# A change to a kernel

A Trainium2 kernel in Tile for eight cores. Each change is traced through the code before it is run; then its result is given, and at the end why.

## The inputs

From the reference program:

~~~python
D_MODEL = 1024
BATCH = 1
SEQ = 512
DEPTH = 2
N_MIXERS = 4
EXPAND = 2
D_INNER = EXPAND * D_MODEL
NORM_EPS = 1e-6
ROPE_THETA = 10000.0
Q_BLOCK = 128
A_HEADS = 16
A_HEAD_DIM = D_INNER // A_HEADS
A_IDX_HEADS = 16
A_IDX_DIM = 64
A_TOPK_MAX = 256
A_SPLITS = (A_HEADS * A_HEAD_DIM, A_HEAD_DIM, A_HEAD_DIM, A_IDX_HEADS * A_IDX_DIM, A_IDX_DIM, A_IDX_HEADS, D_INNER)
B_HEADS = 16
B_HEAD_DIM = D_INNER // B_HEADS
B_CONFIGS = ((128, 1), (512, 4), (2048, 16))
C_HEADS = 8
C_QK_DIM = D_MODEL // C_HEADS
C_V_DIM = D_INNER // C_HEADS
C_CHUNK = 128
C_SPLITS = (C_HEADS * C_QK_DIM, C_HEADS * C_QK_DIM, D_INNER, D_INNER)
D_HEADS = 16
D_K_DIM = D_INNER // D_HEADS
D_V_DIM = D_INNER // D_HEADS
D_CHUNK = 64
kernel_name = "hybrid_dsa_dilated_retnet_hgrn2_trunk"
_drawn_inputs = setup_float32
def setup_float32(seed: int = 0) -> dict:
    key = jax.random.key(0)
    ks = jax.random.split(key, 13)
    a_cols = sum(A_SPLITS)
    c_cols = sum(C_SPLITS)
    na, nb_, nc, nd = (_n_layers_of(m) for m in range(N_MIXERS))
    def w(k, shape, fan_in):
        return jax.random.normal(k, shape, jnp.float32) * (fan_in ** -0.5)
    return {
        "x": jax.random.normal(ks[0], (BATCH, SEQ, D_MODEL), jnp.float32),
        "norm_g": 1.0 + 0.02 * jax.random.normal(ks[1], (DEPTH, D_MODEL), jnp.float32),
        "final_g": 1.0 + 0.02 * jax.random.normal(ks[2], (D_MODEL,), jnp.float32),
        "a_w_in": w(ks[3], (na, D_MODEL, a_cols), D_MODEL),
        "a_w_out": w(ks[4], (na, D_INNER, D_MODEL), D_INNER),
        "b_w_in": w(ks[5], (nb_, D_MODEL, 4 * D_INNER), D_MODEL),
        "b_w_out": w(ks[6], (nb_, D_INNER, D_MODEL), D_INNER),
        "c_w_in": w(ks[7], (nc, D_MODEL, c_cols), D_MODEL),
        "c_w_out": w(ks[8], (nc, D_INNER, D_MODEL), D_INNER),
        "d_w_in": w(ks[9], (nd, D_MODEL, 4 * D_INNER), D_MODEL),
        "d_w_out": w(ks[10], (nd, D_INNER, D_MODEL), D_INNER),
        "hgrn_lb_logits": 0.5 * jax.random.normal(ks[11], (DEPTH, D_INNER), jnp.float32),
    }
def setup_float32(seed=0):
    import zlib
    import numpy as np
    out = dict(_drawn_inputs(seed))
    spreads = {}
    factors = {'norm_g': 4.63, 'final_g': 2.786}
    for name, (base, spread) in spreads.items():
        noise = np.random.default_rng([zlib.crc32(name.encode()), seed]).standard_normal(out[name].shape)
        drawn = base * np.exp(spread * noise) if base else spread * noise
        out[name] = __import__('jax').numpy.asarray(drawn.astype(out[name].dtype))
    for name, factor in factors.items():
        out[name] = (out[name] * factor).astype(out[name].dtype)
    return out
def setup_inputs():
    return {k: jnp.asarray(v).astype(jnp.bfloat16) for k, v in setup_float32(0).items()}
~~~

## The kernel

This version passes the check below. Parts that the changes do not touch are left out, as marked.

~~~python
import numpy as np
import ml_dtypes
import concourse.bass as bass
from concourse import mybir
from concourse.libnrt import ArmIdentity
from concourse.kernels.custom_comms.operand import get_peer_info
F32 = mybir.dt.float32
F16 = mybir.dt.float16
BF = mybir.dt.bfloat16
ALU = mybir.AluOpType
ACT = mybir.ActivationFunctionType
AX = mybir.AxisListType
G = [list(range(8))]
ET = mybir.EngineType
ENG = {ET.PE, ET.Activation, ET.DVE, ET.Pool}
NR = 5
WS = 1024.0
def input_shard_spec():
    return {}
def _tables():
    f = (10000.0 ** (-np.arange(0, 128, 2) / 128.0)).astype(np.float32)
    t = np.arange(512).astype(np.float32)
# ... lines 23 to 54 left out
    for p in range(128):
        j = p % 32
        iqrot[p, 0] = ci[tn, j]
        iqrot[p, 1] = -si[tn, j] if p < 64 else si[tn, j]
    rot1 = np.zeros((128, 2, 512), np.float16)
    for p in range(128):
        rot1[p, 0] = c[tk, p % 64]
        rot1[p, 1] = s[tk, p % 64]
    b1 = np.zeros((128, 512), np.float16)
    tau = tk[:128]
    for blk in range(4):
        d = 128 * (3 - blk) + tau[:, None] - tau[None, :]
        m = (d >= 0) * ((d <= 128).astype(int) + (d % 4 == 0) + (d % 16 == 0))
        v = np.where(m > 0, np.log(np.maximum(m, 1)), -60000.0)
        b1[:, blk * 128:(blk + 1) * 128] = -v
    misc = np.zeros((128, 776), np.float32)
    for b in range(4):
        for r in range(8):
            for il in range(16):
                p = r * 16 + il
                misc[16 * b + il, b * 128 + p] = 1.0
                misc[p, 512 + b * 64 + 16 * b + il] = 1.0
                misc[p, 768 + r] = 1.0
    bf = ml_dtypes.bfloat16
    return dict(own=own, qrot=qrot, cm=cm.astype(bf), iqrot=iqrot, rot1=rot1, b1=b1, misc=misc.astype(bf), ident=np.eye(128).astype(bf))
def kernel(tc, ins, outs):
    nc = tc.nc
    V, S, P, T, Q = nc.vector, nc.scalar, nc.gpsimd, nc.tensor, nc.sync
    tb = {k: nc.inline_tensor(v, name="tb_" + k) for k, v in _tables().items()}
    x = ins["x"][0]
    aw = ins["a_w_in"][0].rearrange("(k p) c -> p k c", p=128)
    awo = ins["a_w_out"][0].rearrange("(h p) c -> p h c", p=128)
    bw = ins["b_w_in"][0].rearrange("(k p) (g c) -> p k g c", p=128, g=4)
    bwo = ins["b_w_out"][0].rearrange("(h p) c -> p h c", p=128)
    out = outs[0][0]
    with tc.sbuf_pool(name="sb", bufs=1) as sb, tc.sbuf_pool(name="wk", bufs=2) as wk, \
            tc.psum_pool(name="ps", bufs=6) as ps, tc.psum_pool(name="pacc", bufs=2) as pacc:
        def bank(shape=(128, 512), dt=F32, name="p"):
            return ps.tile(list(shape), dt, tag="p", name=name)
        def abank(shape=(128, 512), dt=F32, name="o"):
            return pacc.tile(list(shape), dt, tag="o", name=name)
        share = {"fa0": "xin", "fa1": "xin1x", "wikf": "sz1x", "q1": "wq", "q2": "wz", "sz1": "zz", "th": "iqrot", "hgd0": "sqj", "hgd1": "wiqf",
                 "sz": "xT", "Sr": "iqd", "Sl": "xin", "hgF": "iqb", "h2s": "hs", "Sm": "iqa", "Sa": "iqb", "below": "iqb", "r1": "sz1x", "rz": "iqr", "fo": "xo",
                 "cs": "qd", "vT1": "qst", "v1": "zd", "htok": "wq", "h2": "zz", "zh": "iqa", "th1": "sz1x", "poz": "iqr", "qh10": "kall", "pTa": "xin1", "pTb": "wkv",
                 "m0": "wik", "m1": "wikh", "m2": "wikl", "xg": "xoh", "e00": "xoh", "e01": "iqh", "e10": "iql", "e11": "vall",
                 "qh00": "W2", "qh11": "kc", "oz10": "mb", "oz11": "cm",
                 "self_": "wiq", "qsw": "iqr", "iqp": "wiqh", "iqsw": "xin", "qr": "wiql", "oz": "wiq", "b1": "zst"}
        def st(shape, dt, name):
            return sb.tile(list(shape), dt, name=name, tag=share.get(name, name))
        def gate(tile_ap, dep_ap):
            P.tensor_copy(tile_ap, dep_ap)
        idb = st([128, 128], BF, "idb")
        xo = st([64, 1024], BF, "xo")
        own = st([64, 244], F32, "own")
        gT = st([128, 16], BF, "gT")
        xT = st([128, 8, 512], BF, "xT")
        xoT = st([128, 8, 64], BF, "xoT")
        wkv = st([128, 8, 256], BF, "wkv")
        wik = st([128, 8, 80], BF, "wik")
        wiq = st([128, 8, 128], BF, "wiq")
        iqrot = st([128, 2, 512], F32, "iqrot")
        qrot = st([128, 2, 64], F32, "qrot")
        misc = st([128, 776], BF, "misc")
        cm = st([64, 512], BF, "cm")
        wq = st([128, 8, 256], BF, "wq")
        wz = st([128, 8, 256], BF, "wz")
        S.dma_start_transpose(out=gT[:].unsqueeze(1), in_=ins["norm_g"][:, :].rearrange("l (k p) -> (l k) p", p=128))
        pid = Q.partition_id()
        own_x = x.rearrange("(i c) d -> c i d", c=8)[bass.ds(pid, 1), :, :].rearrange("c i d -> (c i) d")
        Q.dma_start(out=wiq[:], in_=aw[:, :, bass.ds(pid * 128 + 2304, 128)])
        Q.dma_start(out=xo[:], in_=own_x)
        Q.dma_start(out=idb[:], in_=tb["ident"][:, :])
        Q.dma_start_transpose(out=xT[:, 0:4, :], in_=x[:, 0:512])
        Q.dma_start_transpose(out=xT[:, 4:8, :], in_=x[:, 512:1024])
        Q.dma_start(out=wik[:], in_=aw[:, :, 3328:3408])
        Q.dma_start(out=iqrot[:], in_=tb["iqrot"][:, :, :])
        Q.dma_start(out=own[:], in_=tb["own"][bass.ds(pid, 1), :, :].rearrange("c i d -> (c i) d"))
        Q.dma_start(out=misc[:], in_=tb["misc"][:, :])
        Q.dma_start(out=qrot[:], in_=tb["qrot"][bass.ds(pid, 1), :, :, :].rearrange("c p a i -> (c p) a i"))
        Q.dma_start(out=wkv[:], in_=aw[:, :, 2048:2304])
        id16 = st([128, 128], F16, "id16")
        idf = st([64, 64], F32, "idf")
        onesb = st([128, 128], BF, "onesb")
        ones16 = st([128, 128], F16, "ones16")
        onesf = st([128, 128], F32, "onesf")
        mhalf = st([128, 1], F32, "mhalf")
        wrm = st([128, 512], F16, "wrm")
        def warm(n):
            pw = bank()
            for _ in range(n):
                T.matmul(pw[:], ones16[:], wrm[:], start=True, stop=True)
        sq = st([64, 1024], F32, "sqj")
        ssq = st([64, 1], F32, "ssq")
        ms = st([64, 1], F32, "ms")
        rst = st([64, 1], F32, "rst")
        xoh = st([128, 8, 64], F16, "xoh")
        wg = st([128, 2, 8, 256], F16, "xh")
        gf = st([128, 2, 8], F32, "gf")
        gs = st([128, 8], F32, "gs")
        wiqh = st([128, 8, 128], F16, "wiqh")
        wiql = st([128, 8, 128], F16, "wiql")
        wiqf = st([128, 8, 128], F32, "wiqf")
        wikf = st([128, 8, 80], F32, "wikf")
        wikh = st([128, 8, 80], F16, "wikh")
        wikl = st([128, 8, 80], F16, "wikl")
        with tc.manual_schedule(engines=ENG | {ET.SP}):
            P.memset(ones16[:], 1.0)
            P.memset(wrm[:], 0.0)
            P.memset(mhalf[:], -0.5)
            P.memset(onesf[:], 1.0)
            P.memset(onesb[:], 1.0)
            warm(11)
            pxo = bank([128, 8, 64], BF)
            for k in range(8):
                T.transpose(pxo[:, k, :], xo[:, k * 128:(k + 1) * 128], idb[0:64, 0:64])
            warm(3)
            V.tensor_copy(gf[:].rearrange("p l k -> p (l k)"), gT[:])
            V.tensor_scalar(gs[:], gf[:, 0, :], WS, None, ALU.mult)
            hf = (slice(0, 4), slice(4, 8))
            for e in hf:
                for t in range(2):
                    V.tensor_tensor(wiqf[:, e, :].rearrange("p k (t h j) -> p k t h j", t=2, h=2)[:, :, t, :, :],
                                    wiq[:, e, :].rearrange("p k (h t j) -> p k t h j", h=2, t=2)[:, :, t, :, :],
                                    gs[:, e].unsqueeze(2).unsqueeze(3).to_broadcast([128, 4, 2, 32]), ALU.mult)
                S.copy(wiqh[:, e, :], wiqf[:, e, :])
            S.copy(xoT[:], pxo[:])
            S.activation(sq[:], xo[:], ACT.Square, accum_out=ssq[:])
            for e in hf:
                V.tensor_tensor(wiql[:, e, :], wiqf[:, e, :], wiqh[:, e, :], ALU.subtract)
            V.tensor_scalar(ms[:], ssq[:], 1.0 / 1024, 1e-6, ALU.mult, ALU.add)
            P.tensor_copy(idf[:], idb[0:64, 0:64])
            P.tensor_copy(id16[:], idb[:])
            P.tensor_tensor(rst[:], ms[:], mhalf[0:64, :], ALU.pow)
            V.tensor_tensor(wikf[:], wik[:], gs[:].unsqueeze(2).to_broadcast([128, 8, 80]), ALU.mult)
            V.tensor_copy(wikh[:], wikf[:])
            V.tensor_tensor(wikl[:], wikf[:], wikh[:], ALU.subtract)
            P.tensor_tensor(xoh[:], xoT[:], gf[:, 0, :].unsqueeze(2).to_broadcast([128, 8, 64]), ALU.mult)
            iall = st([128, 8, 2, 64], F16, "iall")
            kall = st([128, 8, 64], F16, "kall")
            vall = st([128, 4, 128], F16, "vall")
            iqd = st([128, 2, 8, 64], F16, "iqd")
            ex1 = tc.collective(replica_groups=G, shared_outs=[iall[:], kall[:], vall[:], iqd[:]], sems=4, stream="e1")
            cc = ex1.__enter__()
            ro = st([64, 192], F32, "ro")
            piq = abank()
            for e in hf:
                for j, w_ in enumerate((wiqh, wiql)):
                    for k in range(e.start, e.stop):
                        T.matmul(piq[:], w_[:, k, :], xT[:, k, :], start=(k == 0 and j == 0), stop=(k == 7 and j == 1))
            warm(4)
# ... lines 205 to 224 left out
            def rope_tok(dst, src, cos, sin, d, nm):
                ta = st([64, 2 * d], F32, nm + "a")
                tb_ = st([64, 2 * d], F32, nm + "b")
                cb = cos.unsqueeze(1).to_broadcast([64, 2, d])
                V.tensor_tensor(ta[:].rearrange("p (t j) -> p t j", t=2), src.rearrange("p (t j) -> p t j", t=2), cb, ALU.mult)
                V.tensor_tensor(tb_[:, 0:d], src[:, d:2 * d], sin, ALU.mult)
                V.tensor_tensor(tb_[:, d:2 * d], src[:, 0:d], sin, ALU.mult)
                V.tensor_tensor(dst[:, 0:d], ta[:, 0:d], tb_[:, 0:d], ALU.subtract)
                V.tensor_tensor(dst[:, d:2 * d], ta[:, d:2 * d], tb_[:, d:2 * d], ALU.add)
            ikr = st([64, 64], F32, "ikr")
# ... lines 235 to 238 left out
            V.tensor_tensor(iqh[:], c8(ta), c8(tb2), ALU.add)
            V.tensor_copy(kst[:, 1, :].rearrange("p (a j) -> p a j", a=2), ikr[:].unsqueeze(1).to_broadcast([64, 2, 64]))
            V.scalar_tensor_tensor(iwr[:, 1, :], pk2[:, 64:80], 1.0 / WS, iwr[:, 0, :], ALU.mult, ALU.subtract)
            V.tensor_tensor(kst[:, 2, 0:64], ikr[:], kst[:, 1, 0:64], ALU.subtract)
            iwm = st([128, 2, 4, 2, 8], F32, "iwm")
            iwp = st([128, 2, 4, 2], F32, "iwp")
            def spread():
                for l in range(2):
                    V.tensor_tensor(iwm[:, l, :, :, :], piw[:, :, 16 * l:16 * l + 16].rearrange("p b (r g) -> p b g r", g=2),
                                    misc[:, 768:776].unsqueeze(1).unsqueeze(1).to_broadcast([128, 4, 2, 8]), ALU.mult)
                V.tensor_reduce(iwp[:], iwm[:], AX.X, ALU.add)
            W2 = st([128, 8, 2, 64], F16, "W2")
            sTb = misc[:, 512:768].rearrange("p (b i) -> p b i", b=4).unsqueeze(2).to_broadcast([128, 4, 2, 64])
            def w2(e):
                P.tensor_tensor(W2[:, :, e, :].rearrange("p (b g) i -> p b g i", b=4), sTb, iwp[:, e, :, :].unsqueeze(3).to_broadcast([128, 4, 2, 64]), ALU.mult)
            warm(4)
            pit = bank([128, 2, 64], F16)
            for a in range(2):
                T.transpose(pit[:, a, :], kst[:, a + 1, :], id16[0:64, 0:64])
            piw = bank([128, 4, 32])
            for b in range(4):
                T.matmul(piw[:, b, :], misc[0:64, b * 128:(b + 1) * 128], iwr[:].rearrange("p l r -> p (l r)"), start=True, stop=True)
            prr = bank([128, 64])
            T.matmul(prr[:], rst[:].to_broadcast([64, 128]), idf[:], start=True, stop=True)
            iT = st([128, 2, 64], F16, "iT")
            S.copy(iT[:], pit[:])
            pk = bank([64, 256])
            for k in range(8):
                T.matmul(pk[:], xoh[:, k, :], wkv[:, k, :], start=(k == 0), stop=(k == 7))
            n0 = cc.remote_dma_broadcast_einops(iall[:], iT[:], remote_sem=cc.sems[3], repeat="R p a i -> S p R a i")
            rrow = st([128, 64], F32, "rrow")
            S.copy(rrow[:], prr[:])
            def do_iql():
                V.tensor_tensor(iqr[:], c8(ta), iqh[:], ALU.subtract)
                V.tensor_tensor(iql[:], iqr[:], c8(tb2), ALU.add)
            tot = 0
            for hl, src in ((0, iqh), (1, iql)):
                if hl:
                    do_iql()
                    spread()
                for t in range(2):
                    tot += cc.remote_dma_broadcast_einops(
                        iqd[hl * 64 + t * 32:hl * 64 + t * 32 + 32, :, :, :], src[t * 64:t * 64 + 64, :, :],
                        remote_sem=cc.sems[2], rearrange="R (h j) S i -> S j h R i", sizes=dict(h=2, j=32))
            gate(wq[0:1, 0, 0:1], iql[0:1, 0, 0:1])
            gate(wz[0:1, 0, 0:1], iql[0:1, 0, 0:1])
            gate(cm[0:1, 0:1], iql[0:1, 0, 0:1])
            Q.dma_start(out=wq[:], in_=aw[:, :, bass.ds(pid * 256, 256)])
            Q.dma_start(out=wz[:], in_=aw[:, :, bass.ds(pid * 256 + 3408, 256)])
            Q.dma_start(out=cm[:], in_=tb["cm"][bass.ds(pid, 1), :, :].rearrange("c i d -> (c i) d"))
            w2(0)
            w2(1)
            cc.wait_inc(cc.sems[3], n0, acquire=[iall[:]])
            cc.wait_inc(cc.sems[2], tot, acquire=[iqd[:]])
            qst = st([128, 2, 8, 64], F16, "qst")
            zst = st([128, 2, 8, 64], F16, "zst")
            qd = st([128, 2, 8, 64], F16, "qd")
            qsw = st([128, 2, 8, 64], F16, "qsw")
            zd = st([128, 8, 2, 64], F16, "zd")
            def proj(w_, dst, h, late=False):
                pq = bank([128, 512])
                for k in range(8):
                    T.matmul(pq[:], wg[:, w_, k, h * 128:(h + 1) * 128], xT[:, k, :], start=(k == 0), stop=(k == 7))
                ev = lambda: S.copy(dst[:, h, :, :], ci8(pq[:]))
                if late:
                    return ev
                ev()
            def a2a(dst, recv, nm):
                with tc.collective(replica_groups=G, shared_outs=[recv[:]], sems=1, stream=nm) as cc:
                    n1 = cc.remote_dma_broadcast_einops(recv[:], dst[:], remote_sem=cc.sems[0], rearrange="R p h S i -> S p R h i")
                    cc.wait_inc(cc.sems[0], n1, acquire=[recv[:]])
            warm(5)
            mb = st([128, 512], BF, "mb")
            P.memset(mb[64:128, :], 0.0)
            def kslot(tile, a, nb, lo=0, hi=128):
                return tile[lo:hi, :, a, :].rearrange("p r (k i) -> p k r i", k=4)[:, 0:nb, :, :]
            iqp = st([128, 2, 4, 8, 16], F16, "iqp")
            for g in range(2):
                V.tensor_copy(iqp[:, g, :, :, :], iqd[:, g, :, :].rearrange("p r (b i) -> p b r i", b=4))
            rope_tok(kst[:, 0, :], pk[:, 0:128], ro[:, 0:64], ro[:, 64:128], 64, "rk")
            vst = st([64, 128], F16, "vst")
            V.tensor_scalar(vst[:], pk[:, 128:256], rst[:], 0.5, ALU.mult, ALU.mult)
            qrs = st([128, 2, 64], F32, "qrs")
            V.scalar_tensor_tensor(qrs[:], qrot[:], 128.0 ** -0.5, rrow[:].unsqueeze(1).to_broadcast([128, 2, 64]), ALU.mult, ALU.mult)
            wo0 = [sb.tile([128, 4, 1024], BF, name="wo0", tag="wo%d" % j) for j in range(4)]
            wl1 = st([128, 8, 4, 256], BF, "wl1")
            rot1 = st([128, 2, 512], F16, "rot1")
            b1 = st([128, 512], F16, "b1")
            gF = st([128, 512], BF, "gF")
            wos = [(j, e) for j in range(4) for e in range(2)]
            def load_wo0(js):
                for j, e in js:
                    Q.dma_start(out=wo0[j][:, e * 2:e * 2 + 2, :], in_=awo[:, j * 4 + e * 2:j * 4 + e * 2 + 2, :])
            xg = st([128, 8, 64], F16, "xg")
            P.tensor_tensor(xg[:], xoT[:], gf[:, 1, :].unsqueeze(2).to_broadcast([128, 8, 64]), ALU.mult)
            idF = st([128, 128], F32, "idF")
            P.tensor_copy(idF[:], idb[:])
            selb = st([128, 4, 2, 128], BF, "selb")
            qr = st([128, 4, 8, 2, 16], F16, "qr")
            selb = st([128, 4, 2, 128], BF, "selb")
            for g in range(2):
                P.tensor_copy(selb[:, :, g, :], misc[:, 0:512].rearrange("p (b q) -> p b q", b=4))
            kc = st([128, 4, 128], F16, "kc")
            def kv_path():
                pkt = bank([128, 64], F16)
                T.transpose(pkt[:], kst[:, 0, :], id16[0:64, 0:64])
                kT = st([128, 64], F16, "kT")
                S.copy(kT[:], pkt[:])
                n1 = cc.remote_dma_broadcast_einops(kall[:], kT[:], remote_sem=cc.sems[0], repeat="R p i -> S p R i")
                n2 = cc.remote_dma_broadcast_einops(vall[:], vst[:], remote_sem=cc.sems[1], repeat="R (k i) f -> S (R i) k f", sizes=dict(k=4, i=16))
                gate(wo0[0][0:1, 0, 0:1], wz[0:1, 0, 0:1])
                load_wo0(wos[:2])
                P.tensor_tensor(wg[:, 0, 4:8, :], wq[:, 4:8, :], gf[:, 0, 4:8].unsqueeze(2).to_broadcast([128, 4, 256]), ALU.mult)
                for k in range(2, 8, 2):
                    P.tensor_tensor(wg[:, 1, k:k + 2, :], wz[:, k:k + 2, :], gf[:, 0, k:k + 2].unsqueeze(2).to_broadcast([128, 2, 256]), ALU.mult)
                cc.wait_inc(cc.sems[0], n1, acquire=[kall[:]])
                cc.wait_inc(cc.sems[1], n2, acquire=[vall[:]])
                ex1.__exit__(None, None, None)
                P.tensor_copy(kc[:].rearrange("p k (r i) -> p k r i", r=8), kall[:].rearrange("p r (k i) -> p k r i", k=4))
            def wq_(ks):
                for k in ks:
                    S.activation(wg[:, 0, k, :], wq[:, k, :], ACT.Copy, scale=gf[:, 0, k:k + 1])
            pscf = abank([128, 512])
            psc = pscf[0:64, :]
            tiles = [(b, g) for b in (3, 2, 1, 0) for g in range(2)]
            rel = {}
            def score(b, g):
                N = 128 * (b + 1)
                pr = bank([128, 512])
                T.matmul(pr[:, 0:N], iqp[:, g, b, :, :], kslot(iall, 0, b + 1), start=True, stop=False)
                T.matmul(pr[:, 0:N], iqp[:, g, b, :, :], kslot(iall, 1, b + 1), start=False, stop=True)
                rh = wk.tile([128, 512], F16, tag="rh", name="rh", bufs=4)
                S.activation(rh[:, 0:N], pr[:, 0:N], ACT.Relu)
                rl = wk.tile([128, 512], F16, tag="rl", name="rl", bufs=4)
                V.scalar_tensor_tensor(rl[:, 0:N], pr[:, 0:N], 0.0, rh[:, 0:N], ALU.max, ALU.subtract)
                rel[(b, g)] = (rh, rl)
            def ssum(n, b, g):
                N = 128 * (b + 1)
                rh, rl = rel[(b, g)]
                for e, r_ in enumerate((rh, rl)):
                    T.matmul(pscf[:, 0:N], W2[:, 2 * b + g, :, :], r_[:, 0:N], start=(n == 0 and e == 0), stop=(n == 7 and e == 1))
            for n in range(11):
                if n < 8:
                    score(*tiles[n])
                    if n == 1:
                        kv_path()
                    if 3 <= n < 7:
                        wq_((n - 3,))
                if n >= 3:
                    ssum(n - 3, *tiles[n - 3])
            Sl = st([64, 512], F32, "Sl")
            S.copy(Sl[:, 128:512], pscf[64:128, 128:512])
            S.copy(Sl[:, 0:128], pscf[64:128, 0:128])
            late = {}
            for k in range(2):
                S.activation(wg[:, 1, k, :], wz[:, k, :], ACT.Copy, scale=gf[:, 0, k:k + 1])
            proj(0, qst, 0)
            late[0] = proj(0, qst, 1, True)
            late[1] = proj(1, zst, 0, True)
            late[2] = proj(1, zst, 1, True)
            warm(20)
            lo = st([64, 1], F32, "lo")
            Sr = st([64, 512], F32, "Sr")
            V.tensor_tensor_reduce(Sr[:], psc, Sl[:], 1.0, 3e38, ALU.add, ALU.min, lo[:])
            Sa = st([64, 512], F32, "Sa")
            hi = st([64, 1], F32, "hi")
            V.tensor_tensor_reduce(Sa[:], Sr[:], cm[:], 1.0, -3e38, ALU.add, ALU.max, hi[:])
            V.tensor_scalar(hi[:], hi[:], lo[:], 1e-30, ALU.subtract, ALU.max)
            inv = st([64, 1], F32, "inv")
            V.reciprocal(inv[:], hi[:])
            nb = st([64, 1], F32, "nb")
            V.tensor_scalar(nb[:], lo[:], inv[:], -1.0, ALU.mult, ALU.mult)
            Sn = st([64, 512], F16, "Sn")
            S.activation(Sn[:], Sa[:], ACT.Relu, scale=inv[:], bias=nb[:])
            Sm = st([64, 512], F32, "Sm")
            q1 = st([128, 2, 8, 64], F32, "q1")
            q2 = st([128, 2, 8, 64], F32, "q2")
            exq = tc.collective(replica_groups=G, shared_outs=[qd[:], qsw[:]], sems=2, stream="e2q")
            ccq = exq.__enter__()
            def sendq(h):
                pat = "R p S i -> S p R i"
                n = ccq.remote_dma_broadcast_einops(qd[:, h, :, :], qst[:, h, :, :], remote_sem=ccq.sems[h], rearrange=pat)
                for c in (0, 64):
                    n += ccq.remote_dma_broadcast_einops(qsw[c:c + 64, h, :, :], qst[64 - c:128 - c, h, :, :], remote_sem=ccq.sems[h], rearrange=pat)
                return n
            def gotq(h, n):
                ccq.wait_inc(ccq.sems[h], n, acquire=[qd[:, h, :, :], qsw[:, h, :, :]])
            def qro(h, a):
                if a < 2:
                    P.tensor_tensor((q1, q2)[a][:, h, :, :], (qd, qsw)[a][:, h, :, :], qrs[:, a, :].unsqueeze(1).to_broadcast([128, 8, 64]), ALU.mult)
                else:
                    P.tensor_tensor(qr[:, :, :, h, :], q1[:, h, :, :].rearrange("p r (b i) -> p b r i", b=4),
                                    q2[:, h, :, :].rearrange("p r (b i) -> p b r i", b=4), ALU.subtract)
            cnt = st([64, NR + 1, 3], F32, "cnt")
            lev = st([64, NR], F32, "lev")
            thrs = st([64, NR + 1, 3], F32, "thrs")
            td = st([64, NR, 3], F32, "td")
            j3 = st([64, 3], F32, "j3")
            junk = [st([64, 512], F16, "junk%d" % e) for e in range(2)]
            junk2 = st([64, 512], F16, "junk2")
            for r in range(NR):
                t_ = own[:, 241:244] if r == 0 else thrs[:, r, :]
                S.activation(junk2[:], Sn[:], ACT.Sign, bias=t_[:, 2:3], scale=-1.0, accum_out=cnt[:, r, 2:3])
                if r in (0, 2, 3):
                    late[max(r - 1, 0)]()
                if r == 0:
                    nlo = st([64, 1], F32, "nlo")
                    P.tensor_scalar(nlo[:], lo[:], -1.0, None, ALU.mult)
                if r == 4:
                    S.activation(Sm[:], Sa[:], ACT.Identity, bias=nlo[:])
                if r == 0:
                    nq = sendq(0)
                    gotq(0, nq)
                    qro(0, 0)
                    nq = sendq(1)
                    gate(wo0[1][0:1, 0, 0:1], qst[0:1, 1, 0, 0:1])
                    load_wo0(wos[2:4])
                    qro(0, 1)
                    qro(0, 2)
                    gotq(1, nq)
                    exq.__exit__(None, None, None)
                if r == 3:
                    qro(1, 0)
                    exz = tc.collective(replica_groups=G, shared_outs=[zd[:]], sems=1, stream="e2z")
                    ccz = exz.__enter__()
                    nz = ccz.remote_dma_broadcast_einops(zd[:], zst[:], remote_sem=ccz.sems[0], rearrange="R p h S i -> S p R h i")
                    gate(wo0[2][0:1, 0, 0:1], zst[0:1, 0, 0, 0:1])
                    qro(1, 1)
                    qro(1, 2)
                    ccz.wait_inc(ccz.sems[0], nz, acquire=[zd[:]])
                    exz.__exit__(None, None, None)
                V.tensor_scalar(junk[0][:], Sn[:], t_[:, 0:1], 0.0, ALU.is_lt, ALU.add, accum_out=cnt[:, r, 0:1])
                if r:
                    V.tensor_tensor(td[:, r, :], t_, own[:, 211 + 3 * r:214 + 3 * r], ALU.add)
                V.tensor_scalar(junk[1][:], Sn[:], t_[:, 1:2], 0.0, ALU.is_lt, ALU.add, accum_out=cnt[:, r, 1:2])
                V.scalar_tensor_tensor(j3[:], cnt[:, r, :], 1.0, own[:, 208:211], ALU.mult, ALU.is_le, accum_out=lev[:, r:r + 1])
                V.scalar_tensor_tensor(thrs[:, r + 1, :], own[:, 226 + 3 * r:229 + 3 * r], lev[:, r:r + 1], td[:, r, :] if r else own[:, 211:214], ALU.mult, ALU.add)
            load_wo0(wos[4:])
            for k in range(0, 8, 2):
                for e in range(2):
                    Q.dma_start(out=wl1[:, k + e, :, :], in_=bw[:, k + e, :, bass.ds(pid * 256, 256)])
            Q.dma_start(out=rot1[:], in_=tb["rot1"][:, :, :])
            Q.dma_start(out=b1[:], in_=tb["b1"][:, :])
            for e in range(2):
                Q.dma_start(out=gF[64 * e:64 * e + 64, :], in_=ins["final_g"][512 * e:512 * e + 512].unsqueeze(0).to_broadcast([64, 512]))
            zz = st([128, 16, 64], F32, "zz")
            P.tensor_tensor(zz[:], zd[:].rearrange("p r h i -> p (r h) i"), rrow[:].unsqueeze(1).to_broadcast([128, 16, 64]), ALU.mult)
            up = st([64, 1], F32, "up")
            V.tensor_scalar(up[:], thrs[:, NR, 0:1], 3.0 * 4.0 ** -(NR + 1), None, ALU.add)
            S.activation(junk2[:], Sn[:], ACT.Sign, bias=up[:], scale=-1.0, accum_out=cnt[:, NR, 0:1])
            below = st([64, 512], F32, "below")
            V.scalar_tensor_tensor(below[:], Sn[:], up[:], Sm[:], ALU.is_lt, ALU.mult)
            m8 = st([64, 8], F32, "m8")
            V.max(m8[:], below[:])
            rk = st([64, 1], F32, "rk")
            V.tensor_scalar(rk[:], cnt[:, NR, 0:1], 272.0, 258.0, ALU.min, ALU.max)
            thr = st([64, 1], F32, "thr")
            j8 = st([64, 8], F32, "j8")
            V.scalar_tensor_tensor(j8[:], own[:, 192:200], rk[:], m8[:], ALU.is_equal, ALU.mult, accum_out=thr[:])
            V.tensor_scalar(mb[0:64, :], Sm[:], thr[:], -1e30, ALU.is_lt, ALU.mult)
            th = st([128, 16, 64], F32, "th")
            sz = st([128, 16, 64], F32, "sz")
            def silu():
                S.activation(th[:], zz[:], ACT.Tanh, scale=0.5)
                for sl in (slice(32, 64), slice(0, 32)):
                    P.tensor_tensor(sz[:, :, sl], zz[:, :, sl], th[:, :, sl], ALU.mult)
                    P.tensor_tensor(sz[:, :, sl], sz[:, :, sl], zz[:, :, sl], ALU.add)
            oz = st([128, 16, 64], F16, "oz")
            pSs, pms, dns, dgs, pes, po0 = {}, {}, {}, {}, {}, {}
            def rows0(b):
                N = 128 * (b + 1)
                for g in range(2):
                    pS = bank([128, 512])
                    T.matmul(pS[:, 0:N], qr[:, b, 4 * g:4 * g + 4, :, :], kc[:, 0:b + 1, :], start=True, stop=False)
                    T.matmul(pS[:, 0:N], selb[:, b, g, :], mb[:, 0:N], start=False, stop=True)
                    pSs[(b, g)] = pS
            def soft0(b, mid=None):
                N = 128 * (b + 1)
                pms[b] = wk.tile([128, 2, 512], F16, tag="pm", name="pm", bufs=3)
                dns[b] = wk.tile([128, 2], F32, tag="dn", name="dn", bufs=4)
                for g in range(2):
                    mx = wk.tile([128, 1], F32, tag="mx0", name="mx0", bufs=8)
                    V.tensor_reduce(mx[:], pSs[(b, g)][:, 0:N], AX.X, ALU.max, negate=True)
                    S.activation(pms[b][:, g, 0:N], pSs[(b, g)][:, 0:N], ACT.Exp, bias=mx[:], accum_out=dns[b][:, g:g + 1])
                if mid:
                    mid()
            def diag0(b):
                rd = wk.tile([128, 2], F32, tag="rd", name="rd", bufs=2)
                V.reciprocal(rd[:], dns[b][:])
                dgs[b] = wk.tile([128, 2, 128], F16, tag="dgr", name="dgr", bufs=2)
                for g in range(2):
                    V.tensor_scalar(dgs[b][:, g, :], id16[:], rd[:, g:g + 1], None, ALU.mult)
            lates = []
            def late0():
                while lates:
                    lates.pop(0)()
            def tr0(b, engs, evs="SV"):
                pe = wk.tile([128, 4, 256], F16, tag="pe", name="pe", bufs=3)
                for n, k0 in enumerate(range(0, b + 1, 2)):
                    nk = min(2, b + 1 - k0)
                    pt = bank([128, 2, 256])
                    for k in range(k0, k0 + nk):
                        for g in range(2):
                            T.matmul(pt[:, k - k0, g * 128:(g + 1) * 128], pms[b][:, g, k * 128:(k + 1) * 128], dgs[b][:, g, :], start=True, stop=True)
                    eng = S.copy if engs[n] == "S" else V.tensor_copy
                    def ev(eng=eng, o=pe[:, k0:k0 + nk, :], i=pt[:, 0:nk, :]):
                        eng(o, i)
                    if engs[n] in evs:
                        ev()
                    else:
                        lates.append(ev)
                pes[b] = pe
            def pv0(b):
                j = b // 2
                if b % 2:
                    po0[j] = abank([128, 2, 256])
                for k in range(b + 1):
                    T.matmul(po0[j][:, b % 2, :], vall[:, k, :], pes[b][:, k, :], start=(k == 0), stop=(k == b))
            def v4(ap):
                return ap.rearrange("p b (h i) -> p b h i", i=16)
            def fin0(j):
                V.tensor_tensor(oz[:, :, 32 * j:32 * j + 32].rearrange("p h (b i) -> p b h i", b=2), v4(po0[j][:]), sz[:, :, 32 * j:32 * j + 32].rearrange("p h (b i) -> p b h i", b=2), ALU.mult)
# ... lines 561 to 584 left out
            hg = [st([128, 2, 64], F16, "hg%d" % p) for p in range(4)]
            hs = st([128, 8, 64], BF, "hs")
            hgd = [st([128, 2, 8, 2, 64], F16, "hgd%d" % a) for a in range(2)]
            r1 = st([128, 8, 64], F16, "r1")
            ex3 = tc.collective(replica_groups=G, shared_outs=[hgd[0][:], hgd[1][:], r1[:]], sems=5, stream="e3")
            cc = ex3.__enter__()
            for p in range(4):
# ... lines 592 to 597 left out
                for k in range(2):
                    d = p * 2 + k
                    V.scalar_tensor_tensor(hg[p][:, k, :], py[:, k, :], gf[:, 1, d:d + 1], xg[:, d, :], ALU.mult, ALU.add)
                V.tensor_tensor(hT[:, two, :], py[:], xoT[:, two, :], ALU.add)
                S.activation(hs[:, two, :], hT[:, two, :], ACT.Square)
                n1 = cc.remote_dma_broadcast_einops(hgd[p // 2][:, p % 2, :, :, :], hg[p][:], remote_sem=cc.sems[p], repeat="R p k i -> S p R k i")
            def hm(k):
                return hgd[k // 4][:, (k // 2) % 2, :, k % 2, :].rearrange("p r (k i) -> p k r i", k=4)
            pqk = {(g, 0): bank() for g in range(2)}
            def r1x(ks, h, g):
                for k in ks:
                    T.matmul(pqk[(g, h)][:], wl1[:, k, g, h * 128:(h + 1) * 128], hm(k), start=(k == 0), stop=(k == 7))
            def got(p):
                cc.wait_inc(cc.sems[p], n1, acquire=[hgd[p // 2][:, p % 2, :, :, :]])
# ... lines 612 to 624 left out
            pr_ = bank([128, 64])
            T.matmul(pr_[:], r_[:].to_broadcast([64, 128]), idf[:], start=True, stop=True)
            r1o = st([128, 64], F16, "n1rr")
            V.tensor_copy(r1o[:], pr_[:])
# ... lines 629 to 635 left out
            wo1 = [sb.tile([128, 4, 1024], BF, name="wo1", tag="wo%d" % j) for j in range(4)]
# ... lines 637 to 642 left out
            for a in range(2):
                V.tensor_tensor(cs[:, a, :].rearrange("p (k r i) -> p k r i", k=4, r=8), rot1[:, a, :].rearrange("p (k r i) -> p k r i", k=4, r=8), r1k, ALU.mult)
            rz16 = st([128, 512], F16, "rz16")
            P.tensor_copy(rz16[:].rearrange("p (k r i) -> p k r i", k=4, r=8), r1k)
            qkh = {}
            def rope1(g, h, W=V):
                m = [st([128, 512], F16, "m%d" % (2 * g + j)) for j in range(2)]
                o_ = st([128, 512], F16, "qh%d%d" % (g, h))
                e = es[(g, h)]
                W.tensor_tensor(m[0][:], e[:], cs[:, 0, :], ALU.mult)
                W.tensor_tensor(m[1][:], e[:], cs[:, 1, :], ALU.mult)
                V.tensor_tensor(o_[0:64, :], m[0][0:64, :], m[1][64:128, :], ALU.subtract)
                V.tensor_tensor(o_[64:128, :], m[0][64:128, :], m[1][0:64, :], ALU.add)
                qkh[(g, h)] = o_
            es = {}
            def evac(g, h):
                e = st([128, 512], F16, "e%d%d" % (g, h))
                S.activation(e[:], pqk[(g, h)][:], ACT.Copy, scale=(-128.0 ** -0.5 if g == 0 else 1.0))
                es[(g, h)] = e
            evac(0, 0)
# ... lines 663 to 673 left out
            def rows1(h):
                for b in (3, 2, 1, 0):
                    N = 128 * (b + 1)
                    if b:
                        pS = bank([128, 512])
                    o = 0 if b else 256
                    T.matmul(pS[:, o:o + N], qkh[(0, h)][:, b * 128:(b + 1) * 128], qkh[(1, h)][:, 0:N], start=True, stop=True)
                    pS1[(h, b)] = pS[:, o:o + N]
            def soft1(h, bs):
                if h not in dn1:
                    dn1[h] = wk.tile([128, 4], F32, tag="dn1", name="dn1")
                for b in bs:
                    N = 128 * (b + 1)
                    mx = wk.tile([128, 1], F32, tag="mx", name="mx", bufs=8)
                    jk = wk.tile([128, 512], F32, tag="pm", name="jk", bufs=3)
                    V.tensor_tensor_reduce(jk[:, 0:N], pS1[(h, b)], b1[:, (3 - b) * 128:512], 1.0, 3e38, ALU.add, ALU.min, mx[:])
                    pm1[(h, b)] = wk.tile([128, 512], F16, tag=("rh", "rl")[b % 2], name="pm1", bufs=4)
                    S.activation(pm1[(h, b)][:, 0:N], jk[:, 0:N], ACT.Exp, scale=-1.0, bias=mx[:], accum_out=dn1[h][:, b:b + 1])
            def diag1(h, bs):
                lo_, n = min(bs), len(bs)
                rd = wk.tile([128, 4], F32, tag="rd1", name="rd1", bufs=4)
                V.reciprocal(rd[:, 0:n], dn1[h][:, lo_:lo_ + n])
                for b in bs:
                    dg1[(h, b)] = wk.tile([128, 128], F16, tag="dgr1", name="dgr1", bufs=8)
                    V.tensor_scalar(dg1[(h, b)][:], id16[:], rd[:, b - lo_:b - lo_ + 1], None, ALU.mult)
            pt1 = {}
            def trm(h):
                for b in (3, 2, 1, 0):
                    if b:
                        pt = bank([128, 4, 128])
                    o = 0 if b else 2
                    pt1[(h, b)] = pt[:, o:o + b + 1, :]
                    for k in range(b + 1):
                        T.matmul(pt[:, o + k, :], pm1[(h, b)][:, k * 128:(k + 1) * 128], dg1[(h, b)][:], start=True, stop=True)
            def tre(h, eng):
                for b in (3, 2, 1, 0):
                    (S.copy if eng[3 - b] == "S" else V.tensor_copy)(pT1[h][:, 0:b + 1, b * 128:(b + 1) * 128], pt1[(h, b)])
            pvs = {}
            def vproj(h, ks):
                if h not in pvs:
                    pvs[h] = abank([128, 512])
                for k in ks:
                    T.matmul(pvs[h][:], wl1[:, k, 2, h * 128:(h + 1) * 128], hm(k), start=(k == 0), stop=(k == 7))
                if ks[-1] == 7:
                    V.tensor_tensor(vT1[:, h, :], pvs[h][:], rz16[:], ALU.mult)
            def vtr(h):
                pv = bank([128, 4, 128], F16)
                for k2 in range(4):
                    T.transpose(pv[:, k2, :], vT1[:, h, k2 * 128:(k2 + 1) * 128], id16[:])
                S.mul(v1[:, :, h * 128:h * 128 + 128], pv[:], 0.5)
            zp = {}
            def zmm(h):
                zp[h] = bank([128, 512])
                for k in range(8):
                    T.matmul(zp[h][:], wl1[:, k, 3, h * 128:(h + 1) * 128], hm(k), start=(k == 0), stop=(k == 7))
            def zsilu(h):
                z1 = wk.tile([128, 512], F32, tag="pe", name="z1", bufs=3)
                V.tensor_tensor(z1[:], zp[h][:], rz16[:], ALU.mult)
                t1 = wk.tile([128, 512], F32, tag="t1", name="t1")
                S.activation(t1[:], z1[:], ACT.Tanh, scale=0.5)
                P.tensor_tensor(t1[:], t1[:], z1[:], ALU.mult)
                P.tensor_tensor(sz1[:, h, :], t1[:], z1[:], ALU.add)
# ... lines 736 to 739 left out
            def zhalf(a):
                pz = bank([128, 256])
                pzh.append(pz)
                for k in range(8):
                    T.matmul(pz[:], wl1[:, k, 3, 128:256], hm(k)[:, 2 * a:2 * a + 2, :, :], start=(k == 0), stop=(k == 7))
            def zf1(a):
                sl = slice(a * 256, a * 256 + 256)
                V.tensor_tensor(zh[:, sl], pzh[a][:], rz16[:, sl], ALU.mult)
                S.activation(th1[:, sl], zh[:, sl], ACT.Tanh, scale=0.5)
            def zf2(a):
                sl = slice(a * 256, a * 256 + 256)
                if a == 0:
                    V.tensor_tensor(oz1[1][:, :, 0:32].rearrange("p c (k i) -> p k c i", k=2), po1[1][:, sl].rearrange("p (k c i) -> p k c i", k=2, c=8),
                                    poz[:, sl].rearrange("p (k c i) -> p k c i", k=2, c=8), ALU.mult)
                    return
                V.tensor_tensor(poz[:, sl], po1[1][:, sl], zh[:, sl], ALU.mult)
                for k in range(2 * a, 2 * a + 2):
                    sk = slice(k * 128, k * 128 + 128)
                    V.scalar_tensor_tensor(oz1[1][:, :, 16 * k:16 * k + 16], th1[:, sk].rearrange("p (c i) -> p c i", c=8),
                                           1.0, poz[:, sk].rearrange("p (c i) -> p c i", c=8), ALU.add, ALU.mult)
            def send1(h):
                return cc4.remote_dma_broadcast_einops(od[h][:], oz1[h][:], remote_sem=cc4.sems[h], rearrange="R p S i -> S p R i")
            def pv1(h, bs):
                if h not in po1:
                    po1[h] = abank()
                for b in bs:
                    for k in range(b + 1):
                        T.matmul(po1[h][:, b * 128:(b + 1) * 128], v1[:, k, h * 128:(h + 1) * 128], pT1[h][:, k, b * 128:(b + 1) * 128], start=(k == 0), stop=(k == b))
            def fin1(h):
                V.tensor_tensor(oz1[h][:].rearrange("p c (k i) -> p k c i", k=4), po1[h][:].rearrange("p (k c i) -> p k c i", k=4, c=8),
                                sz1[:, h, :].rearrange("p (k c i) -> p k c i", k=4, c=8), ALU.mult)
                return send1(h)
            h2 = st([128, 4, 2, 64], F32, "h2")
            h2s = st([128, 4, 2, 64], BF, "h2s")
            fo = st([128, 512], BF, "fo")
            hv = hT[:].rearrange("p (h k) i -> p k h i", h=2)
            def wout1(h, a):
                py = bank([128, 2, 2, 64])
                for k in range(2):
                    for e in range(2):
                        d = e * 4 + 2 * a + k
                        for r in range(8):
                            T.matmul(py[:, k, e, :], wo1[r // 2][:, 2 * (r % 2) + h, d * 128:(d + 1) * 128], od[h][:, r, :], start=(r == 0), stop=(r == 7))
                V.tensor_tensor((hv if h == 0 else h2)[:, 2 * a:2 * a + 2, :, :], py[:], hv[:, 2 * a:2 * a + 2, :, :], ALU.add)
# ... lines 784 to 824 left out
            ex4.__exit__(None, None, None)
            fa = st([128, 8, 512], BF, "fa0")
            ex5 = tc.collective(replica_groups=G, shared_outs=[fa[:]], sems=4, stream="e5")
            cc = ex5.__enter__()
# ... lines 829 to 831 left out
            def trn(a):
                for k in range(2 * a, 2 * a + 2):
                    T.transpose(pth[a][:, (k - 2 * a) * 128:(k - 2 * a + 1) * 128], h2[:, k, :, :].rearrange("p h i -> p (h i)"), idF[:])
            def ssum(a):
                for k in range(2 * a, 2 * a + 2):
                    for e in range(2):
                        for o in range(2):
                            T.matmul(ps2[64 * o:64 * o + 64, :], h2s[:, k, e, :], onesb[:, 0:1], start=(k == 0 and e == 0), stop=(k == 3 and e == 1))
            def sq2(a):
                S.activation(h2s[:, 2 * a:2 * a + 2, :, :], h2[:, 2 * a:2 * a + 2, :, :], ACT.Square)
            def gmul(a):
                V.tensor_tensor(hgF[:, a * 256:a * 256 + 256], pth[a][:], gF[:, a * 256:a * 256 + 256], ALU.mult)
            wout1(1, 0)
            sq2(0)
# ... lines 846 to 857 left out
            V.tensor_scalar(fo[:, 0:256], hgF[:, 0:256], r2[:], None, ALU.mult)
            S.activation(fo[:, 256:512], hgF[:, 256:512], ACT.Copy, scale=r2[:])
        pas = {a.logical: a.pa for a in (ArmIdentity(k, n=128) for k in range(128))}
        for arm in tc.SwitchCoreId([ET.Pool, ET.SP], n=128):
# ... lines 862 to 883 left out
~~~

## The check

Each version is built for the chip and then run in the instruction-level simulator with its race detector on. The run must end, and the outputs must be finite and agree with the reference within bounds. A version can fail by a data race, a semaphore race, a deadlock, NaN or inf, wrong values, a read of memory that it has not written, or a refusal by the build. The simulator fills memory that was never written with NaN and refuses most reads of bytes that still belong to an earlier tile. Tile gives a tile its slot at its first write; tiles of one tag take their slots in the order in which the code first writes them, while other ready work may be reordered; a deadlock over slots is found when the kernel is built.

## Change 1, to the kernel above

~~~diff
--- before.py
+++ after.py
@@ -132,6 +132,11 @@
         Q.dma_start(out=misc[:], in_=tb["misc"][:, :])
         Q.dma_start(out=qrot[:], in_=tb["qrot"][bass.ds(pid, 1), :, :, :].rearrange("c p a i -> (c p) a i"))
         Q.dma_start(out=wkv[:], in_=aw[:, :, 2048:2304])
+        rot1 = st([128, 2, 512], F16, "rot1")
+        gF = st([128, 512], BF, "gF")
+        Q.dma_start(out=rot1[:], in_=tb["rot1"][:, :, :])
+        for e in range(2):
+            Q.dma_start(out=gF[64 * e:64 * e + 64, :], in_=ins["final_g"][512 * e:512 * e + 512].unsqueeze(0).to_broadcast([64, 512]))
         id16 = st([128, 128], F16, "id16")
         idf = st([64, 64], F32, "idf")
         onesb = st([128, 128], BF, "onesb")
@@ -322,9 +327,7 @@
             V.scalar_tensor_tensor(qrs[:], qrot[:], 128.0 ** -0.5, rrow[:].unsqueeze(1).to_broadcast([128, 2, 64]), ALU.mult, ALU.mult)
             wo0 = [sb.tile([128, 4, 1024], BF, name="wo0", tag="wo%d" % j) for j in range(4)]
             wl1 = st([128, 8, 4, 256], BF, "wl1")
-            rot1 = st([128, 2, 512], F16, "rot1")
             b1 = st([128, 512], F16, "b1")
-            gF = st([128, 512], BF, "gF")
             wos = [(j, e) for j in range(4) for e in range(2)]
             def load_wo0(js):
                 for j, e in js:
@@ -348,7 +351,7 @@
                 n2 = cc.remote_dma_broadcast_einops(vall[:], vst[:], remote_sem=cc.sems[1], repeat="R (k i) f -> S (R i) k f", sizes=dict(k=4, i=16))
                 gate(wo0[0][0:1, 0, 0:1], wz[0:1, 0, 0:1])
                 load_wo0(wos[:2])
-                P.tensor_tensor(wg[:, 0, 4:8, :], wq[:, 4:8, :], gf[:, 0, 4:8].unsqueeze(2).to_broadcast([128, 4, 256]), ALU.mult)
+                P.tensor_tensor(wg[:, 0, 3:8, :], wq[:, 3:8, :], gf[:, 0, 3:8].unsqueeze(2).to_broadcast([128, 5, 256]), ALU.mult)
                 for k in range(2, 8, 2):
                     P.tensor_tensor(wg[:, 1, k:k + 2, :], wz[:, k:k + 2, :], gf[:, 0, k:k + 2].unsqueeze(2).to_broadcast([128, 2, 256]), ALU.mult)
                 cc.wait_inc(cc.sems[0], n1, acquire=[kall[:]])
@@ -382,7 +385,7 @@
                     score(*tiles[n])
                     if n == 1:
                         kv_path()
-                    if 3 <= n < 7:
+                    if 3 <= n < 6:
                         wq_((n - 3,))
                 if n >= 3:
                     ssum(n - 3, *tiles[n - 3])
@@ -406,10 +409,8 @@
             V.tensor_scalar(hi[:], hi[:], lo[:], 1e-30, ALU.subtract, ALU.max)
             inv = st([64, 1], F32, "inv")
             V.reciprocal(inv[:], hi[:])
-            nb = st([64, 1], F32, "nb")
-            V.tensor_scalar(nb[:], lo[:], inv[:], -1.0, ALU.mult, ALU.mult)
             Sn = st([64, 512], F16, "Sn")
-            S.activation(Sn[:], Sa[:], ACT.Relu, scale=inv[:], bias=nb[:])
+            V.tensor_scalar(Sn[:], Sa[:], lo[:], inv[:], ALU.subtract, ALU.mult)
             Sm = st([64, 512], F32, "Sm")
             q1 = st([128, 2, 8, 64], F32, "q1")
             q2 = st([128, 2, 8, 64], F32, "q2")
@@ -459,11 +460,11 @@
                     exq.__exit__(None, None, None)
                 if r == 3:
                     qro(1, 0)
+                    qro(1, 1)
                     exz = tc.collective(replica_groups=G, shared_outs=[zd[:]], sems=1, stream="e2z")
                     ccz = exz.__enter__()
                     nz = ccz.remote_dma_broadcast_einops(zd[:], zst[:], remote_sem=ccz.sems[0], rearrange="R p h S i -> S p R h i")
                     gate(wo0[2][0:1, 0, 0:1], zst[0:1, 0, 0, 0:1])
-                    qro(1, 1)
                     qro(1, 2)
                     ccz.wait_inc(ccz.sems[0], nz, acquire=[zd[:]])
                     exz.__exit__(None, None, None)
@@ -477,10 +478,7 @@
             for k in range(0, 8, 2):
                 for e in range(2):
                     Q.dma_start(out=wl1[:, k + e, :, :], in_=bw[:, k + e, :, bass.ds(pid * 256, 256)])
-            Q.dma_start(out=rot1[:], in_=tb["rot1"][:, :, :])
             Q.dma_start(out=b1[:], in_=tb["b1"][:, :])
-            for e in range(2):
-                Q.dma_start(out=gF[64 * e:64 * e + 64, :], in_=ins["final_g"][512 * e:512 * e + 512].unsqueeze(0).to_broadcast([64, 512]))
             zz = st([128, 16, 64], F32, "zz")
             P.tensor_tensor(zz[:], zd[:].rearrange("p r h i -> p (r h) i"), rrow[:].unsqueeze(1).to_broadcast([128, 16, 64]), ALU.mult)
             up = st([64, 1], F32, "up")
~~~

### Trace

1. Hunks in order.
 a. Setup: `rot1` and `gF` are allocated and loaded on `Q` right after `wkv`, before `manual_schedule` opens. Three DMAs, tags "rot1" and "gF".
 b. The later `st` calls for those two names go.
 c. `kv_path`: the Pool product into `wg[:, 0, ...]` grows from k 4:8 to 3:8, with broadcast `[128, 5, 256]`.
 d. The score loop: `if 3 <= n < 6` instead of `< 7`, so the ScalarE scaling of `wg[:, 0, k, :]` loses one k.
 e. `nb` goes. `Sn` comes from `V.tensor_scalar(Sn[:], Sa[:], lo[:], inv[:], ALU.subtract, ALU.mult)` instead of a ScalarE Relu.
 f. At r == 3, `qro(1, 1)` moves ahead of the "e2z" collective's opening.
 g. The three late DMAs for `rot1` and `gF` go; the one for `b1` stays.

2. Hunks a, b and g: can the early writes share bytes with another tile? `st` uses `share.get(name, name)`. Neither "rot1" nor "gF" is a key, and neither appears among the dictionary's values: the nearest are "iqrot", "iqr" and "xin". The printed code has no other tile of those tags. With `bufs=1`, each tag owns one slot for the whole kernel, so the early first write waits for no release and delays no later tile. The space total is the same sum of tags: `rot1` is 2*512*2 = 2048 bytes and `gF` 1024 bytes per partition, both present before. No growth.

3. Are the new DMAs complete and legal? `rot1` is `[128, 2, 512]` F16 from a table `np.zeros((128, 2, 512), np.float16)`: no cast. `gF` gets partitions 0:64 for e=0 and 64:128 for e=1, from `final_g` 0:512 and 512:1024, broadcast in the source. A source may repeat. The input is bfloat16 and so is `gF`. All 128 partitions are covered before `gmul` reads them. The names are bound in the same function before the later closures use them. Tile orders the readers (`cs` from `rot1`, `gmul` from `gF`) behind these writes.

4. Do they disturb the transposing loads queued before them? The transposes into `gT` and `xT` are all issued from `Q`, one stream. The Trainium skill's DMA page restricts two transposing streams, and says a transpose next to ordinary DMAs needs nothing. The added DMAs are ordinary. They also have no `gate`, but the slots have no earlier owner, so nothing need hold them back.

5. Hunks c and d: is every k of `wg[:, 0, :, :]` written exactly once? In the loop, n=3 gives `wq_((0,))`, n=4 gives k=1, n=5 gives k=2, and n=6 now gives none. Pool writes 3:8, that is 3, 4, 5, 6 and 7. The union is 0..7 without overlap. The operands are `[128, 5, 256]` for `wg`, `wq` and the broadcast `gf[:, 0, 3:8]`, all in SBUF, which Pool can access. `proj(0, qst, 0)` reads k = 0..7 afterwards, in code order. `wg[:, 1]` is untouched: Pool has 2..7, ScalarE 0 and 1. Closed by the index count.

6. Hunk f: `qro(1, 1)` reads `qsw[:, 1]` and `qrs`, and writes `q2[:, 1]`. The receipt of `qsw[:, 1]` is `gotq(1, nq)` at r == 0, before `exq.__exit__`. At r == 3 that is long past on Pool's own stream. `qro(1, 2)` still follows both of its inputs. Moving one Pool product ahead of `exz.__enter__()` only postpones the opening, equally on all cores. The send's count `nz` and its `wait_inc` stay paired; no wait left with the move.

7. Hunk e, legality. `tensor_scalar` on VectorE takes two pointer scalars, `lo` and `inv`, both `[64, 1]` F32. The skill's Vector page requires the same dtype for two pointer scalars, and that holds. `Sa` is F32 in SBUF, the output F16 in SBUF, both at 64 partitions. `lo` is written by the first `tensor_tensor_reduce`, `inv` by `V.reciprocal`, both earlier on VectorE, and Tile supplies the same-engine waits. The printed readers of `nb` as a tile were only the old Relu; `kslot` has its own parameter of that name.

8. Hunk e, values on allowed columns. `lo` is the minimum of `Sr` over all 512 columns, so where the mask adds 0, `Sa - lo >= 0` and the result lies in 0..1, as before. The old form was `Sa*inv + (-lo*inv)`, clamped at 0; the new one subtracts first, which cancels no worse. Relu did nothing there beyond rounding.

9. Hunk e, values on masked columns. Formerly these became 0; now they are negative. Who reads `Sn`? First, the two `ALU.is_lt` counts. Second, `ACT.Sign` with `scale=-1.0` and a threshold bias. Third, `below`, which is `is_lt` times `Sm`. A masked 0 is below any positive threshold and a negative number is too; Sign gives +1 either way. The threshold tables are in the left-out part of `_tables`, but the last threshold gets `3.0 * 4.0 ** -(NR + 1)` added, which fits a grid inside 0..1 and above 0. `below` multiplies a flag of 1 by `Sm`, which comes from `Sa` and not from `Sn`. So counts, `rk`, `m8` and `thr` come out as before.

10. Could the negative number overflow F16? The value of `cm` is in left-out lines. If it is of the size of the `-1e30` used for `mb`, then `(Sa - lo)*inv` is beyond 65504 in magnitude and the F16 `Sn` would hold -inf in masked columns. Does it breed a NaN? `-inf < t` is 1. Sign of `+inf + t` is +1. `below` uses only the flag. No printed line multiplies or subtracts `Sn` itself afterwards. So an infinity would stay in an intermediate and reach no output. Whether the simulator objects to an infinite intermediate is not settled by any printed line; the Trainium skill does not say.

11. Rows with few allowed columns: `hi - lo` is clamped at 1e-30, so `inv` is at most about 1e30. An allowed column equal to `lo` gives `0 * inv` = 0, not NaN, because `lo` and `inv` are finite. A masked column may reach fp32 -inf, with the same consequence as in step 10. Subtracting before multiplying also avoids any inf minus inf.

12. Ordering of `Sn`: the writer moves from ScalarE to VectorE. The readers on ScalarE (`junk2`) now wait across engines and those on VectorE follow the writer; Tile tracks both through the tile. `Sa` is still read by `Sm` at r == 4.

13. Weighing. Tags, index coverage, collective counts and operand rules all close. The riskiest new access is the unclamped F16 write of `Sn`, possibly -inf in masked columns; it is closed for values by the `is_lt` and Sign readers, and left open only for an intermediate finiteness check with an unseen mask value. The forecast is a pass, with NaN or inf as the main alternative.

Verdict before the run: it passes the check (chance of passing: 68 in 100).

### Result

The version produced NaN or inf.

~~~text
concourse.bass_interp.WorkerFailure: Worker process crashed during simulation: 1 (exit code 1), 2 (exit code 1), 3 (exit code 1), 4 (exit code 1), 5 (exit code 1), 6 (exit code 1), 7 (exit code 1), 8 (exit code 1)
Worker 1 raised bass_rust.NonfiniteError: Sn_545 has 16576 nonfinite elements, 50.5859375%
(The other workers' errors are in this exception's `raised`, and on stderr.)
~~~

## Trying a fix

Step 10 found this fault. `Sn` has 16576 nonfinite elements, 50.5859375% of 64 x 512, which suits causally masked columns. The unclamped `V.tensor_scalar(Sn[:], ...)` overflows F16 there. A repair has to clamp at zero before scaling, on VectorE, as the change intended.

~~~diff
--- before.py
+++ after.py
@@ -411,5 +411,6 @@
             V.reciprocal(inv[:], hi[:])
             Sn = st([64, 512], F16, "Sn")
-            V.tensor_scalar(Sn[:], Sa[:], lo[:], inv[:], ALU.subtract, ALU.mult)
+            V.tensor_scalar(Sr[:], Sa[:], lo[:], 0.0, ALU.subtract, ALU.max)
+            V.tensor_scalar(Sn[:], Sr[:], inv[:], None, ALU.mult)
             Sm = st([64, 512], F32, "Sm")
             q1 = st([128, 2, 8, 64], F32, "q1")
~~~

Masked columns become exactly 0 in F32 before `inv` is applied, so even `inv` near 1e30 leaves 0; allowed ones stay in about 0 to 1. `Sr` is free for this: its last printed reader made `Sa`, and no printed later tile takes its tag, so no space is added. `Sm` still comes from the unclamped `Sa`. What remains is a fault elsewhere in the change that the early stop hid, or a threshold shifted by F16 rounding; both look unlikely. Chance of passing: 88 in 100.

The patched version passed the check.

The run confirms that with the clamp ahead of the F16 store the whole change passes in the simulator; it was not run on a chip. The patch cures the overflow, and `nb` stays gone. The clamp did not have to come before the scaling, as the text above the patch says: the old Relu clamped after it, and what counts is that the clamp comes ahead of the F16 store. It gives up the single instruction for `Sn`: VectorE now runs two, with `Sr` as scratch. The run does not show that the -inf alone would have altered an output, and it proves none of the other hunks alone.

## Why change 1 failed

The rule that decides the case comes from the message: the simulator raises NonfiniteError for an intermediate tile, not only for an output. Before the change, `ACT.Relu` with `scale=inv[:], bias=nb[:]` turned the negative masked values into 0 before the F16 store, and nothing else clamped them.

On a chip the -inf would only be compared or reduced to a sign, so only the checker objects (not run).

The trace in hindsight. Step 10 had the right event and closed it for the values only: "So an infinity would stay in an intermediate and reach no output." It left the checker's reaction as unsettled. The check lists "NaN or inf" among the failures, and step 13 still ranked a pass first. Step 10's "No printed line multiplies or subtracts `Sn` itself afterwards" is also too strong: `ACT.Sign` multiplies it by `scale=-1.0` and adds a bias, although that gives no NaN here.

The printed code also bore on the magnitude: `Sn` is F16, `mb` uses -1e30, and `hi` is a maximum taken after adding `cm`, so the mask must push masked columns below the row's largest allowed score. That gives the direction and not the size, since the values of `cm` are in left-out lines. The count places the overflow: the core that owns tokens 0, 8, ..., 504 has the sum of 511 - 8i over i = 0..63, which is 16576, causally masked elements, exactly the number in the message.

Step 8 says of allowed columns that "Relu did nothing there beyond rounding", which is sound, but it did all its work on the masked ones. Steps 2, 3, 5, 7 and 12 hold. Step 4 is false in saying that the transposes are all issued from `Q`: the one into `gT` is `S.dma_start_transpose`, so there are two streams. Its conclusion stands, because the added DMAs are ordinary copies and add no transpose.

Step 6's conclusion also stands, but not because a wait is past on Pool's stream: `wait_inc` by default executes nothing there, and the later read of `qsw[:, 1]` itself waits for the count. Step 9's claim about the counts fits the printed readers, apart from the unseen values in `own` from which all the thresholds are built. The patched version kept the other hunks as they were, and no second fault showed.

To carry over. When a clamping activation is replaced by plain arithmetic into F16, evaluate the masked elements against 65504 as well as the live ones. Under this checker an infinity in an intermediate tile fails the run even if every reader only compares it.
